# A change to a kernel

A Trainium2 kernel in raw Bass. Each change is traced through the code before it is run; then its result is given, and at the end why.

## The inputs

From the reference program:

~~~python
D_MODEL = 1024
BATCH = 1
SEQ = 128
DEPTH = 1
DEC_BATCH = 1
DEC_SEQ = 512
PAST_LEN = 128
GRID_W = 64
N_DIFF_HEADS = 4
DIFF_HEAD_DIM = 64
ATT_WIDTH = N_DIFF_HEADS * 2 * DIFF_HEAD_DIM
N_FOURIER_GROUPS = 4
FOURIER_GROUP_DIM = 128
FOURIER_WIDTH = N_FOURIER_GROUPS * FOURIER_GROUP_DIM
MIX_WIDTH = ATT_WIDTH + FOURIER_WIDTH
IN_WIDTH = 3 * ATT_WIDTH + FOURIER_WIDTH
ROPE_BASE = 10000.0
Q_BLOCK = 128
N_PEER_HEADS = 8
PEER_KEY_DIM = 256
N_KEYS = 128
N_EXPERTS = N_KEYS * N_KEYS
PEER_TOPK = 16
TOKEN_BLOCK = 128
EPS = 1e-6
kernel_name = "hybrid_diffattn_fnet_peer_dit_step"
_drawn_inputs = setup_inputs
def setup_inputs(seed: int = 0) -> dict:
    key = jax.random.key(seed)
    ks = jax.random.split(key, 24)
    f32 = jnp.float32
    nrm = lambda k, shp, sc: jax.random.normal(k, shp, f32) * sc
    D = D_MODEL
    cshape = (DEC_BATCH, DEPTH, PAST_LEN, N_DIFF_HEADS, 2 * DIFF_HEAD_DIM)
    return {
        "x_prompt": nrm(ks[0], (BATCH, SEQ, D), 1.0),
        "x_sample": nrm(ks[1], (DEC_BATCH, DEC_SEQ, D), 1.0),
        "cache_k": nrm(ks[2], cshape, 1.0),
        "cache_v": nrm(ks[3], cshape, 1.0),
        "c": nrm(ks[4], (DEC_BATCH, D), 1.0),
        "c_ctx": nrm(ks[5], (D,), 1.0),
        "w_mod": nrm(ks[6], (DEPTH, D, 6 * D), D ** -0.5),
        "b_mod": nrm(ks[7], (DEPTH, 6 * D), 0.01),
        "norm1_g": 1.0 + nrm(ks[8], (DEPTH, D), 0.05),
        "w_in": nrm(ks[9], (DEPTH, D, IN_WIDTH), D ** -0.5),
        "lam_q1": nrm(ks[10], (DEPTH, DIFF_HEAD_DIM), 0.1),
        "lam_k1": nrm(ks[11], (DEPTH, DIFF_HEAD_DIM), 0.1),
        "lam_q2": nrm(ks[12], (DEPTH, DIFF_HEAD_DIM), 0.1),
        "lam_k2": nrm(ks[13], (DEPTH, DIFF_HEAD_DIM), 0.1),
        "subln_g": 1.0 + nrm(ks[14], (DEPTH, 2 * DIFF_HEAD_DIM), 0.05),
        "w_fourier": nrm(ks[15], (DEPTH, N_FOURIER_GROUPS, FOURIER_GROUP_DIM, FOURIER_GROUP_DIM), FOURIER_GROUP_DIM ** -0.5),
        "w_out": nrm(ks[16], (DEPTH, MIX_WIDTH, D), MIX_WIDTH ** -0.5),
        "norm2_g": 1.0 + nrm(ks[17], (DEPTH, D), 0.05),
        "w_query": nrm(ks[18], (DEPTH, D, N_PEER_HEADS * PEER_KEY_DIM), D ** -0.5),
        "sub_keys": nrm(ks[19], (DEPTH, N_PEER_HEADS, 2, N_KEYS, PEER_KEY_DIM // 2), (PEER_KEY_DIM // 2) ** -0.5),
        "expert_u": nrm(ks[20], (DEPTH, N_EXPERTS, D), D ** -0.5),
        "expert_v": nrm(ks[21], (DEPTH, N_EXPERTS, D), 0.5),
        "final_g": 1.0 + nrm(ks[22], (D,), 0.05),
    }
def setup_inputs(seed=0):
    import zlib
    import numpy as np
    out = dict(_drawn_inputs(seed))
    spreads = {}
    factors = {'lam_q1': 5.712}
    for name, (base, spread) in spreads.items():
        noise = np.random.default_rng([zlib.crc32(name.encode()), seed]).standard_normal(out[name].shape)
        drawn = base * np.exp(spread * noise) if base else spread * noise
        out[name] = __import__('jax').numpy.asarray(drawn.astype(out[name].dtype))
    for name, factor in factors.items():
        out[name] = (out[name] * factor).astype(out[name].dtype)
    return out
~~~

## The kernel

This version passes the check below. Parts that the changes do not touch are left out, as marked.

~~~python
import math
from contextlib import ExitStack
import numpy as np
import concourse.bass as bass
from concourse import mybir
ds = bass.ds
P = 128
D = 1024
KD = D // P
NBLK = 5
NSMP = 4
H = 4
DH = 64
# ... lines 14 to 19 stand in the diff
PH = 8
TOPK = 16
NCAND = 80
NKEY = 128
SLOTS = PH * TOPK
LAM_INIT = 0.8 - 0.6 * math.exp(-0.3 * 0)
EPS = 1e-6
NEG = -3.0e38
WRING = 3
# ... lines 29 to 31 left out
PAIRS = NB1 // 2
SPARSE = (4, 0)
RPB = 4
RR = 8
SEG = NB1 // 4
ORDER = (1, 2, 3, 4, 0)
FIN = (4, 0, 1, 2, 3)
QUAD = 4
# ... lines 40 to 50 stand in the diff
                jobs.append((("headT", c, b - 1), "act"))
            if b == 0 and turned:
                jobs.append((("headT", turned, NBLK - 1), "act"))
    jobs += [(("fold", 0), "act"), (("fold", 1), "dve")]
    units = [(s, g) for s in range(2) for g in range(4)]
    for i, u in enumerate(units):
        jobs += [(("fcos",) + u, "act"), (("fsin",) + u, "dve")]
        if i:
            jobs.append((("fmix",) + units[i - 1], "act"))
    jobs.append((("fmix",) + units[-1], "act"))
    return jobs
def _phase2_jobs():
    jobs = []
    for b in range(NBLK):
        jobs += [(("merge", b, half), "dve") for half in range(2)]
    for b in range(NBLK):
        jobs += [(("h2T", b, half), "act") for half in range(2)]
    def query(b, g):
        return [(("query", b, g), "act"), (("score", b, g), "dve")]
    jobs += query(ORDER[0], 0) + query(ORDER[0], 1)
    for n, b in enumerate(ORDER):
        jobs += query(b, 2) + query(b, 3)
        if n + 1 < NBLK:
            jobs += query(ORDER[n + 1], 0) + query(ORDER[n + 1], 1)
    return jobs
class Banks:
    def __init__(self, jobs, nbanks):
        self.pos = {name: n for n, (name, _) in enumerate(jobs)}
        self.who = [w for _, w in jobs]
        self.nbanks = nbanks
        self.total = len(jobs)
# ... lines 82 to 85 left out
def program(nc, xall, condT, w_mod, b_mod, norm1_g, w_in, lam4, subln_g, w_fourier, w_out, norm2_g,
# ... lines 87 to 92 left out
    with ctx:
# ... lines 94 to 98 left out
        ones = sb("ones", [1, 32])
# ... lines 100 to 116 left out
        XO, G2O, MO, BO, WO, CO = 0, 5120, 7168, 13312, 18432, 35840
        ARENA = 51200
        with ExitStack() as over:
            def laid(name, shape, dt):
                return over.enter_context(nc.sbuf_tensor(name, shape, dt))
            HT_lo = laid("HT_lo", [P, KD, NBLK * P], f32r)
            over_gap = laid("over_gap", [P, BO - G2O], f32)
            HT_hi = laid("HT_hi", [P, KD, NBLK * P], f32r)
            w_lo = laid("w_lo", [P, WRING, KD, NC], f32r)
            w_hi = laid("w_hi", [P, KD, NC], f32r)
        arena = sb("arena", [P, WO])
        with nc.sbuf_tensor("arena_w", [P, ARENA - WO], f32) as arena_w:
            pass
        def cutout(lo, n, rows=slice(0, P)):
            return arena[rows, lo:lo + n] if lo < WO else arena_w[rows, lo - WO:lo - WO + n]
# ... lines 132 to 136 left out
        chunk = cutout(WO, WRING * KD * NC).rearrange("p (r k n) -> p r k n", r=WRING, k=KD)
        H1 = cutout(WO + WRING * KD * NC, 5120).rearrange("p (b d) -> p b d", b=NBLK)
        H2 = [cutout(BO, D)] + [cutout(WO + (MOD_CH + IN_CH) % WRING * KD * NC + b * D, D) for b in range(NSMP)]
        mixT = cutout(WO + WRING * KD * NC, 5120).rearrange("p (k t) -> p k t", k=KD)
        G2 = cutout(G2O, 2048).rearrange("p (c d) -> p c d", c=2)
        M = cutout(MO, 6144).rearrange("p (c w d) -> p c w d", c=2, w=3)
        SC2, SH2, G1 = range(3)
        h2T = cutout(MO, 5120).rearrange("p (k t) -> p k t", k=KD)
# ... lines 145 to 148 left out
        gbuf = cutout(WO, NKEY * P).rearrange("p (i t) -> p i t", i=NKEY)
        lhs1 = [cutout(lo + w * 512, 512).rearrange("p (t n) -> p t n", t=QUAD)
                for lo in (WO + 16384, MO + 5120) for w in range(2)]
# ... lines 152 to 180 left out
        gap = sb("gap", [P, CO - WO - 4096 - 2048 - 8 * TD - 2 * D])
        hT_hi, hT_lo = sb("hT_hi", [P, KD, TD], f32r), sb("hT_lo", [P, KD, TD], f32r)
        U_hi, U_lo = sb("U_hi", [P, 2, KD, P], f32r), sb("U_lo", [P, 2, KD, P], f32r)
        U_in = sb("U_in", [P, 2, KD, P])
        rows_mid = sb("rows_mid", [P, 2, D])
        rowr = ([cutout(BO + 1024 + r * D, D) for r in range(4)] + [rows_mid[:, r, :] for r in range(2)]
                + [rows_late[:, r, :] for r in range(2)])
        tmp2 = [U_in[:, 0].rearrange("p k n -> p (k n)"), U_in[:, 1].rearrange("p k n -> p (k n)"), V_in[:, 0]]
# ... lines 189 to 195 stand in the diff
        sig = creg[:, 14352:14368].rearrange("p (k c) -> p k c", k=KD)
        lamv = creg[:, 14368:14624].rearrange("p (w e) -> p w e", w=4)
        kT = creg[:, 0:3072].rearrange("p (h t) -> p h t", h=H)
        qT = creg[:, 3072:5632].rearrange("p (h t) -> p h t", h=H)
        V = creg[:, 5632:8704].rearrange("p (b n) -> p b n", b=6)
        WtT = creg[:, 8704:9984].rearrange("p (r s n) -> p r s n", r=2, s=5)
        ropet = creg[:, 9984:11008].rearrange("p (w n) -> p w n", w=2)
        heads = creg[:, 11008:12032].rearrange("p (r n) -> p r n", r=2)
        ropec = creg[:, 12032:12544].rearrange("p (w b e) -> p w b e", w=2, b=NSMP)
        ktc = creg[:, 13312:13824]
        F = creg[:, 9984:12544].rearrange("p (b n) -> p b n", b=NBLK)
        dftC = creg[:, 12544:12928].rearrange("p (m n) -> p m n", m=3)
        att = creg[:, 12544:13056]
        squares = creg[:, 9984:10496]
        fold = creg[:, 13824:14848].rearrange("p (m g n) -> p m g n", m=2, g=4)
        wf = creg[:, 14848:15360].rearrange("p (g n) -> p g n", g=4)
        x1_d = nc.dram_tensor("x1_scratch", (NBLK * P, D), f32, kind="Internal").ap()
        gates_d = nc.dram_tensor("gates_scratch", (NB1, P, TD), f32, kind="Internal").ap()
        h2_d = nc.dram_tensor("h2_scratch", (P, D), f32, kind="Internal").ap()
        ps = ctx.enter_context(nc.psum_tensor("ps", [P, 8, NC], f32))
        s_x = sem("s_x"); s_cond = sem("s_cond"); s_const = sem("s_const"); s_bmod = sem("s_bmod")
        s_gbc = sem("s_gbc"); s_kc = sem("s_kc"); s_vc = sem("s_vc"); s_rope = sem("s_rope")
        s_dft = sem("s_dft"); s_wq = sem("s_wq"); s_keys = sem("s_keys"); s_fing = sem("s_fing")
        s_chunk = [sem(f"s_chunk{i}") for i in range(WRING)]
# ... lines 220 to 225 left out
        s_rows = sem("s_rows"); s_bc = sem("s_bc")
        s_sq1 = sem("s_sq1"); s_var1 = sem("s_var1"); s_rstd1 = sem("s_rstd1"); s_h1 = sem("s_h1"); s_mod2 = sem("s_mod2")
        s_scores = sem("s_scores"); s_amax = sem("s_amax"); s_exp = sem("s_exp"); s_w = sem("s_w")
        s_wT = sem("s_wT"); s_wTc = sem("s_wTc"); s_pv = sem("s_pv"); s_praw = sem("s_praw"); s_asq = sem("s_asq"); s_avar = sem("s_avar")
# ... lines 230 to 238 left out
        s_uin = [sem(f"s_uin{i}") for i in range(2)]
        s_vin = [sem(f"s_vin{i}") for i in range(2)]
        s_gin = [sem(f"s_gin{i}") for i in range(2)]
        s_uhi = sem("s_uhi"); s_ulo = sem("s_ulo"); s_vhi = sem("s_vhi"); s_vlo = sem("s_vlo")
        s_a = sem("s_a"); s_ge = sem("s_ge"); s_c = sem("s_c"); s_chi = sem("s_chi"); s_clo = sem("s_clo")
        s_v = sem("s_v"); s_h2out = sem("s_h2out"); s_h2in = sem("s_h2in")
        s_row = [sem(f"s_row{i}") for i in range(RR)]
# ... lines 246 to 251 stand in the diff
        IN_ORDER = {"k": 0, "q": 1, "v": 2, "f": 3}
        IN_COL = {"q": 0, "k": 1, "v": 2, "f": 3}
        w_mod_v = w_mod.rearrange("(k p) n -> p k n", p=P)
        w_in_v = w_in.rearrange("(k p) n -> p k n", p=P)
        w_out_v = w_out.rearrange("(k p) n -> p k n", p=P)
        dftS = chunk[:, DFT_C % WRING].rearrange("p (m s) n -> p m s n", m=2)
        w_query_v = w_query.rearrange("(k p) n -> p k n", p=P)
        UNITS = [(b, h) for b in range(NBLK) for h in range(H)]
        block = ctx.enter_context(nc.Block())
        @block.sync
        def _(sp):
            for i in range(CHUNKS):
                if i == 1:
# ... lines 265 to 275 stand in the diff
                    c = i - OUT_C
                    src = w_out_v[:, :, c * NC:(c + 1) * NC]
                sp.dma_start(chunk[:, i % WRING], src).then_inc(s_chunk[i % WRING], 16)
                if i == DFT_C - 1:
                    sp.wait_ge(s_h1, NBLK)
                    sp.dma_start(dftC, dft_ch_d).then_inc(s_dft, 16)
                    sp.dma_start(wf, w_fourier).then_inc(s_dft, 16)
# ... lines 283 to 345 left out
            for n, b in enumerate(FIN):
# ... lines 347 to 350 left out
        def _(pool):
# ... lines 352 to 355 left out
            def spread_mod(j):
                pool.wait_ge(s_rows, j + 1)
                part, half = j // 2, j % 2
                for q in range(4):
                    c = q % 2
                    cols = slice(half * NC + q // 2 * HC, half * NC + (q // 2 + 1) * HC)
                    if part < 2:
                        dst = M1[:, c, 1 - part, cols]
                    else:
                        dst = G2[:, c, cols] if part == 5 else M[:, c, {2: G1, 3: SH2, 4: SC2}[part], cols]
                    pool.partition_broadcast(dst, rows[32 * q:32 * q + 1, j % 2, :], P).then_inc(s_bc, 1)
            for j in range(4):
                spread_mod(j)
            pool.wait_ge(s_bc, 16)
# ... lines 370 to 372 left out
            for j in range(4, MOD_CH):
                spread_mod(j)
            pool.wait_ge(s_bc, 4 * MOD_CH)
# ... lines 376 to 381 left out
            def stage_rows(k, i, g, count):
                at = (2 * i + g) * RR
                src = idx[:, k, at:at + RR] if isinstance(i, int) else idx[:, k, ds(at, RR)]
                pool.tensor_copy(idxn[:, g, :], src).then_inc(s_ix, 1)
# ... lines 386 to 408 left out
            for n, (table, k) in enumerate(((expert_u, 1), (expert_v, 0), (expert_v, 1))):
                with pool.Fori(0, SLOTS // 16) as i:
                    sixteen(table, k, i, (n + 1) * SLOTS // RR)
            for n, b in enumerate(FIN):
# ... lines 413 to 415 left out
        def _(act):
            act.dma_start(cond[:, :, :], condT).then_inc(s_cond, 16)
            act.dma_start(bmod, b_mod).then_inc(s_bmod, 16)
# ... lines 419 to 421 left out
            act.dma_start(gbc[:, 0, :], norm1_g.unsqueeze(0).broadcast_to([P, D])).then_inc(s_gbc, 16)
            act.dma_start(gbc[:, 1, :], norm2_g.unsqueeze(0).broadcast_to([P, D])).then_inc(s_gbc, 16)
# ... lines 424 to 428 left out
            act.activation(lam[:, 2:4], lam[:, 0:2], ACT.Exp).then_inc(s_lamexp, 1)
            act.wait_ge(s_x, 16)
            for b in range(NBLK):
                if b:
                    act.wait_ge(s_sq1, b)
                act.activation(junk, X[:, b], ACT.Square, accum_out=ss[:, b:b + 1]).then_inc(s_sq1, 1)
            def bank1(*name):
# ... lines 436 to 459 stand in the diff
                        act.wait_ge(s_fill1, B1.pos[("hT", k // 2, 1)] + 1)
                    else:
                        act.wait_ge(s_wused, KD * (ci - 1) + k + 1)
                    act.copy(w_hi[:, k, :], chunk[:, i % WRING, k, :]).then_inc(s_whi, 1)
            for b in range(NBLK):
# ... lines 465 to 472 stand in the diff
                            act.wait_ge(s_fill1, B1.pos[("headT", "k", NBLK - 1)] + 1)
                            act.wait_ge(s_out, 16)
                        act.copy(heads[:, 0, :], bank1("z", c, 0)).then_inc(s_act1, 1)
                        if ci == 0:
                            act.wait_ge(s_act1, B1.emptied(B1.pos[("z", "k", 0)])[1])
                            act.dma_start(state_k, heads[:, 0, :]).then_inc(s_out, 16)
                    else:
                        dst = kT if c == "k" else qT
                        at = (b - 1) * P if c == "q" or b == 1 else b * P
# ... lines 482 to 498 stand in the diff
            units = [(s, g) for s in range(2) for g in range(4)]
            def mix_out(u):
                s, g = u
                src = bank1("fmix", s, g)
                if s == 0:
                    act.copy(mixT[:, 4 + g, 0:P], src[:, 0:P]).then_inc(s_act1, 1)
                else:
                    act.copy(mixT[:, 4 + g, P:NBLK * P], src).then_inc(s_act1, 1)
            for i, u in enumerate(units):
                w = NC if u[0] else P
                src = bank1("fcos", *u)
                act.copy(fstage[:, i % 2, 0, 0:w], src[:, 0:w]).then_inc(s_act1, 1)
# ... lines 511 to 515 left out
            def exps(i):
                b, h = UNITS[i]
                for m in range(2):
# ... lines 519 to 524 left out
                    act.activation(dst, ps[:, 2 * m:2 * m + z_, 0:n_], ACT.Exp, bias=amax[:, i % 2, m:m + 1],
# ... lines 526 to 540 left out
                act.copy(att, ps[:, 6, :]).then_inc(s_praw, 1)
                act.wait_ge(s_praw, b + 1)
                for h in range(H):
                    ins = act.activation(squares[:, h * P:(h + 1) * P], att[:, h * P:(h + 1) * P], ACT.Square,
                                         accum_out=ss4[:, 0, h:h + 1])
                ins.then_inc(s_asq, 1)
            def att_out(b):
                act.wait_ge(s_attT, b + 1)
# ... lines 549 to 554 stand in the diff
                    exps(i + 1)
                if i < len(UNITS):
                    weights_out(i)
                if i % H == 0 and i:
                    att_squares(i // H - 1)
                if i % H == 2 and i > H:
                    att_out(i // H - 1)
# ... lines 562 to 569 left out
            for b in range(NBLK):
                for half in range(2):
                    src = bank2("h2T", b, half).rearrange("p (k t) -> p k t", k=4)
                    act.copy(h2T[:, 4 * half:4 * half + 4, b * P:(b + 1) * P], src).then_inc(s_act2, 1)
            def one_hot(q):
# ... lines 575 to 580 left out
                act.activation(lhs1[q % LR], lhs1[q % LR], ACT.Relu, bias=1.0, scale=-1.0).then_inc(s_lhs1, 1)
# ... lines 582 to 606 left out
            for n, b in enumerate(ORDER):
# ... lines 608 to 655 left out
            for n, b in enumerate(FIN):
# ... lines 657 to 660 left out
        def _(dve):
            steps = [0]
            def link(ins):
                steps[0] += 1
                ins.then_inc(s_step, 1)
                dve.wait_ge(s_step, steps[0])
            dve.wait_ge(s_setp, 1)
            dve.tensor_copy(places[:, :], iota[:, 0:TOPK])
            link(dve.memset(sil[:, :, :, :], 0.0))
            dve.memset(ones[:, :], 1.0).then_inc(s_set, 1)
            dve.wait_ge(s_exps, 1)
            link(dve.tensor_scalar(sig, sig, 1.0, None, ALU.add))
            link(dve.reciprocal(sig, sig))
            dve.tensor_tensor(sil[:, :, :, 0], cond[:, :, :], sig, ALU.mult).then_inc(s_sil, 1)
            dve.wait_ge(s_const, 48)
            link(dve.tensor_tensor(lamv[:, 0:2, :], lamv[:, 0:2, :], lamv[:, 2:4, :], ALU.mult))
            dve.tensor_reduce(lam[:, 0:2], lamv[:, 0:2, :], AX.X, ALU.add).then_inc(s_lamsum, 1)
            dve.wait_ge(s_lamexp, 1)
            link(dve.tensor_tensor(lam[:, 4:5], lam[:, 3:4], lam[:, 2:3], ALU.subtract))
            link(dve.tensor_scalar(lam[:, 5:6], lam[:, 4:5], -LAM_INIT, None, ALU.add))
            dve.tensor_scalar(lam[:, 7:8], gsub[:, :], 1.0 - LAM_INIT, None, ALU.mult).then_inc(s_lam, 1)
            dve.wait_ge(s_sq1, NBLK)
            dve.tensor_scalar(ss[:, :], ss[:, :], 1.0 / D, EPS, ALU.mult, ALU.add).then_inc(s_var1, 1)
            dve.wait_ge(s_bc, 16)
            dve.wait_ge(s_gbc, 32)
            for c in range(2):
                link(dve.scalar_tensor_tensor(out=M1[:, c, 0, :], in0=M1[:, c, 0, :], scalar=1.0,
                                              in1=gbc[:, 0, :], op0=ALU.add, op1=ALU.mult))
            dve.wait_ge(s_rstd1, 1)
            for b in range(NBLK):
                c = min(b, 1)
# ... lines 692 to 702 stand in the diff
                return ps[:, i % 8, :]
            def rope(c, b, count):
                z = bank1("z", c, b)
                if b >= 2:
                    dve.wait_ge(s_fill1, B1.pos[("headT", c, b - 2)] + 1)
                elif c == "q":
                    dve.wait_ge(s_fill1, B1.pos[("headT", "k", 3)] + 1)
                if count:
# ... lines 711 to 716 left out
                cos = ropec[:, 0, b - 1, :].unsqueeze(1).broadcast_to([P, 8, DH])
                sin = ropec[:, 1, b - 1, :].rearrange("p (u w e) -> p u w e", u=2, w=2)
                dve.tensor_tensor(t0, zg, cos, ALU.mult)
                for w in range(2):
                    sw = sin[:, :, w, :].unsqueeze(1).broadcast_to([P, 8, 2, 16])
                    ins = dve.tensor_tensor(t1[:, :, :, w, :], zu[:, :, :, 1 - w, :], sw, ALU.mult)
                steps[0] += 1
                ins.then_inc(s_step, 1)
# ... lines 725 to 731 stand in the diff
                                      ALU.subtract).then_inc(s_wlo, 1)
            for b in range(NBLK):
                for half in range(2):
                    dve.wait_ge(s_hthi, 2 * b + half + 1)
                    at = (slice(None), slice(4 * half, 4 * half + 4), slice(b * P, (b + 1) * P))
                    dve.tensor_tensor(HT_lo[at], ps[:, B1.pos[("hT", b, half)] % 8, :].rearrange("p (k t) -> p k t", k=4),
                                      HT_hi[at].bitcast(f32), ALU.subtract).then_inc(s_dve1, 1)
            weights_low(0)
            dve.wait_ge(s_rope, 32)
            count = 2 * NBLK
            for ci, c in enumerate(("k", "q")):
# ... lines 743 to 752 stand in the diff
            for i, u in enumerate(units):
                w = NC if u[0] else P
                src = bank1("fsin", *u)
                if i >= 2:
                    dve.wait_ge(s_fill1, B1.pos[("fmix",) + units[i - 2]] + 1)
                dve.tensor_copy(fstage[:, i % 2, 1, 0:w], src[:, 0:w]).then_inc(s_dve1, 1)
            dve.wait_ge(s_lam, 1)
# ... lines 760 to 768 left out
            def combine(i):
# ... lines 770 to 772 left out
                link(dve.reciprocal(asum[:, i % 2, :], asum[:, i % 2, :]))
                dve.tensor_tensor(asum[:, i % 2, 1:2], asum[:, i % 2, 1:2], lam[:, 5:6], ALU.mult)
                if i >= 2:
                    dve.wait_ge(s_wT, i - 1)
                link(dve.tensor_scalar(Wt[:, i % 2, 0:n_], probs[:, i % 2, 0, 0:n_], asum[:, i % 2, 0:1], None, ALU.mult))
                dve.scalar_tensor_tensor(out=Wt[:, i % 2, 0:n_], in0=probs[:, i % 2, 1, 0:n_], scalar=asum[:, i % 2, 1:2],
                                         in1=Wt[:, i % 2, 0:n_], op0=ALU.mult, op1=ALU.add).then_inc(s_w, 1)
            def att_var(b):
                dve.wait_ge(s_asq, b + 1)
                dve.tensor_scalar(ss4[:, 0, :], ss4[:, 0, :], 1.0 / P, EPS, ALU.mult, ALU.add).then_inc(s_avar, 1)
            def att_norm(b):
                dve.wait_ge(s_arstd, b + 1)
                a = att.rearrange("p (h e) -> p h e", h=H)
                dve.tensor_tensor(a, a, ss4[:, 1, :].unsqueeze(2).broadcast_to([P, H, P]), ALU.mult).then_inc(s_att, 1)
# ... lines 787 to 798 left out
                dve.wait_ge(s_fill2, i + 1)
                return ps[:, i % 4, :]
            def make_h2(b):
                c = min(b, 1)
                dve.wait_ge(s_sq2, b + 1)
                dve.tensor_scalar(ss[:, b:b + 1], ss[:, b:b + 1], 1.0 / D, EPS, ALU.mult, ALU.add).then_inc(s_var2, 1)
                dve.wait_ge(s_rstd2, b + 1)
# ... lines 806 to 811 stand in the diff
                for half in range(2):
                    cols = slice(half * NC, (half + 1) * NC)
                    src = bank2("merge", b, half)
                    dve.tensor_tensor(H2[b][:, cols], src, M[:, c, G1, cols], ALU.mult).then_inc(s_dve2, 1)
                    dve.wait_ge(s_dve2, B2.emptied(B2.pos[("merge", b, half)])[1])
                    dve.tensor_tensor(X[:, b, cols], X[:, b, cols], H2[b][:, cols], ALU.add).then_inc(s_x1, 1)
                if b:
# ... lines 819 to 829 left out
            def key_tops(b, g, bd=0, share=(0, 0, 0)):
# ... lines 831 to 834 left out
                for c, (hh, w) in enumerate(chains):
# ... lines 836 to 841 left out
                for c, (hh, w) in enumerate(chains):
# ... lines 843 to 845 left out
                for c, (hh, w) in enumerate(chains):
# ... lines 847 to 851 left out
            def pair_tops(g, bd=0, share=(0, 0, 0)):
                hs = slice(2 * g, 2 * g + 2)
                dve.tensor_tensor(cand[:, :, 0:16], best[:, hs, 0, 0:1].broadcast_to([P, 2, 16]),
                                  best[:, hs, 1, :], ALU.add)
                dve.tensor_tensor(cand[:, :, 72:80], best[:, hs, 0, 8:16],
                                  best[:, hs, 1, 0:1].broadcast_to([P, 2, 8]), ALU.add)
                sums = note(dve.tensor_tensor(cand[:, :, 16:72].rearrange("p h (i j) -> p h i j", i=7),
                                              best[:, hs, 0, 1:8].unsqueeze(3).broadcast_to([P, 2, 7, 8]),
                                              best[:, hs, 1, 0:8].unsqueeze(2).broadcast_to([P, 2, 7, 8]), ALU.add))
# ... lines 861 to 879 left out
            def select(n, bd=0, share=(0, 0, 0, 0)):
                b = ORDER[n]
                link(dve.tensor_copy(gsum[:, 1, :], top[:, :, 0]))
# ... lines 883 to 885 left out
                link(dve.tensor_copy(idxf.rearrange("p h w j -> p (h w j)"), besti[:, :, :, :].rearrange("p h w j -> p (h w j)")))
                dve.tensor_scalar(posb[:, :, :], pos[:, :, :], 3, None, ALU.logical_shift_right)
                link(dve.tensor_scalar(pos[:, :, :], pos[:, :, :], 7, None, ALU.bitwise_and))
                link(dve.scalar_tensor_tensor(out=far, in0=flat(posb), scalar=9.0, in1=flat(pos),
                                              op0=ALU.is_equal, op1=ALU.mult))
                dve.tensor_scalar(rowf, flat(posb), -1.0, 0.0, ALU.add, ALU.max)
                dve.tensor_scalar(colf, flat(posb), 1.0, 8.0, ALU.is_equal, ALU.mult)
                link(dve.tensor_tensor(lowf, flat(pos), far, ALU.subtract))
                dve.tensor_tensor(ranks[:, 0, :], rowf, far, ALU.add)
                link(dve.tensor_tensor(ranks[:, 1, :], colf, lowf, ALU.add))
                if bd:
                    dve.wait_ge(s_selfill, bd)
                for w in range(2):
                    gate_quads(bd, share[2 * w])
                    link(dve.tensor_tensor(onehot, ranks[:, w, :].unsqueeze(2).broadcast_to([P, SLOTS, TOPK]),
                                           places[:, :].unsqueeze(1).broadcast_to([P, SLOTS, TOPK]), ALU.is_equal))
                    o4 = onehot.rearrange("p (h s) j -> p h s j", h=PH)
                    eqs = note(dve.tensor_tensor(o4, o4, idxf[:, :, w, :].unsqueeze(2).broadcast_to([P, PH, TOPK, TOPK]), ALU.mult))
                    gate_quads(bd, share[2 * w + 1])
                    dve.wait_ge(s_step, eqs)
                    for n_ in (8, 4, 2):
                        link(dve.tensor_tensor(onehot[:, :, 0:n_], onehot[:, :, 0:n_], onehot[:, :, n_:2 * n_], ALU.add))
                    link(dve.tensor_tensor(sel[:, w, :], onehot[:, :, 0], onehot[:, :, 1], ALU.add))
                dve.tensor_copy(sel1[:, n % 2, :], sel[:, 1, :])
                if b in SPARSE:
                    dve.scalar_tensor_tensor(out=idx[:, SPARSE.index(b), :], in0=sel[:, 0, :], scalar=float(NKEY), in1=sel[:, 1, :],
                                             op0=ALU.mult, op1=ALU.add).then_inc(s_idx, 1)
            def gate_weights(n):
                b = ORDER[n]
                dve.wait_ge(s_gexp, n + 1)
                link(dve.tensor_reduce(gsum[:, 0, :], top[:, :, :], AX.X, ALU.add))
                link(dve.reciprocal(gsum[:, 0, :], gsum[:, 0, :]))
                dve.tensor_tensor(gates[:, min(b, 1), :].rearrange("p (h j) -> p h j", h=PH), top[:, :, :],
                                  gsum[:, 0, :].unsqueeze(2).broadcast_to([P, PH, TOPK]), ALU.mult).then_inc(s_gate, 1)
            def gate_rows(b, p):
# ... lines 921 to 925 left out
                for t in range(QUAD):
                    at = p * QUAD + t
                    ins = dve.tensor_scalar(rhs1[q % RR1][:, t, :], iota[:, :], selT[:, b % 2, 0, at:at + 1],
                                            selT[:, b % 2, 1, at:at + 1], ALU.is_equal, ALU.mult)
# ... lines 930 to 952 left out
            dve.tensor_scalar(downb, iota[:, :], -1.0, None, ALU.mult)
            link(dve.memset(onesb, 0.0))
            dve.memset(onesb[0:1, :], 1.0)
            for n, b in enumerate(ORDER):
# ... lines 957 to 959 left out
            def experts(i, last, row):
                for j in range(2):
# ... lines 962 to 964 left out
                    dve.tensor_tensor(act_t[:, j], act_t[:, j], gate_in[:, j], ALU.mult).then_inc(s_c, 1)
# ... lines 966 to 975 left out
            def dot_row(k):
                def go(i, q):
# ... lines 978 to 980 left out
                    at = (i - 16 * k) * 8 + q
                    dst = dots[:, k, at:at + 1] if isinstance(at, int) else dots[:, k, ds(at, 1)]
                    dve.scalar_tensor_tensor(out=rowr[q], in0=rowr[q], scalar=1.0, in1=h2row[k],
                                             op0=ALU.mult, op1=ALU.mult, accum_out=dst).then_inc(s_used, 1)
                return go
            def add_row(k):
                def go(i, q):
                    dve.wait_ge(s_row[q], 16 * (i + 1))
                    dve.wait_ge(s_used, i * 8 + q)
                    at = (i - 32 - 16 * k) * 8 + q
                    c = dots[:, k, at:at + 1] if isinstance(at, int) else dots[:, k, ds(at, 1)]
                    dve.scalar_tensor_tensor(out=accS[:, k], in0=rowr[q], scalar=c, in1=accS[:, k],
                                             op0=ALU.mult, op1=ALU.add).then_inc(s_used, 1)
                return go
            def coefs(k):
                dve.wait_ge(s_gelu, k + 1)
                dve.tensor_tensor(dots[:, k, :], dots[:, k, :], gates[:, 1 - k, :], ALU.mult).then_inc(s_coef, 1)
                dve.wait_ge(s_coef, k + 1)
            def residual(n):
# ... lines 1000 to 1002 left out
                if b in SPARSE:
# ... lines 1004 to 1006 left out
                    link(dve.tensor_tensor(a, a, G2[:, min(b, 1), :], ALU.mult))
                else:
                    dve.wait_ge(s_v, NB1)
                    a = tmp2[b - 1]
                    link(dve.tensor_tensor(a.rearrange("p (h d) -> p h d", h=2), ps[:, 2 * b:2 * b + 2, :],
                                           G2[:, 1, :].rearrange("p (h d) -> p h d", h=2), ALU.mult))
                dve.tensor_tensor(XF[:, b], XF[:, b], a, ALU.add).then_inc(s_x2, 1)
            def norm3(n):
# ... lines 1015 to 1018 left out
                dve.tensor_scalar(ss[:, b:b + 1], ss[:, b:b + 1], 1.0 / D, EPS, ALU.mult, ALU.add).then_inc(s_var3, 1)
                dve.wait_ge(s_rstd3, n + 1)
                dve.scalar_tensor_tensor(out=XF[:, b], in0=XF[:, b], scalar=rstd[:, b:b + 1], in1=fing,
                                         op0=ALU.mult, op1=ALU.mult).then_inc(s_y, 1)
# ... lines 1023 to 1047 left out
        def _(pe):
            def bank1(*name):
                i = B1.pos[name]
                if i >= 8:
                    who, n = B1.emptied(i - 8)
                    pe.wait_ge(s_act1 if who == "act" else s_dve1, n)
                return ps[:, i % 8, :]
            def chunk_ready(i):
                pe.wait_ge(s_chunk[i % WRING], 16 * (i // WRING + 1))
# ... lines 1057 to 1076 stand in the diff
            for h in range(H):
                last = nc.tensor.transpose(out[:, h * P:(h + 1) * P], ktc[:, h * P:(h + 1) * P], ident[:, :])
            last.then_inc(s_fill1, 1)
            for b in range(NBLK):
                pe.wait_ge(s_h1, b + 1)
                for half in range(2):
                    out = bank1("hT", b, half)
                    for k in range(4):
                        last = nc.tensor.transpose(out[:, k * P:(k + 1) * P],
# ... lines 1086 to 1092 stand in the diff
                pe.wait_ge(s_dve1, B1.emptied(B1.pos[("hT", b, 1)])[1])
                tok = slice(b * P, (b + 1) * P)
                for k in range(KD):
                    if b == 0:
                        pe.wait_ge(s_wlo, KD * IN_ORDER[c] + k + 1)
                    nc.tensor.matmul(out, HT_hi[:, k, tok], w_hi[:, k, :], start=(k == 0), stop=False)
                    last = nc.tensor.matmul(out, HT_lo[:, k, tok], w_hi[:, k, :], start=False, stop=False)
                    if b == NBLK - 1:
                        last.then_inc(s_wused, 1)
                    last = nc.tensor.matmul(out, HT_hi[:, k, tok], w_lo[:, i % WRING, k, :],
                                            start=False, stop=(k == KD - 1))
                last.then_inc(s_fill1, 1)
                if b == NBLK - 1:
                    pe.wait_ge(s_fill1, B1.pos[("z", c, b)] + 1)
                    pe.nop().then_inc(s_chunk_used, 1)
            def headT(c, b):
                out = bank1("headT", c, b)
                who, n = B1.emptied(B1.pos[("z", c, b)])
                pe.wait_ge(s_act1 if who == "act" else s_dve1, n)
# ... lines 1112 to 1118 stand in the diff
                        headT(c, b - 1)
                    if b == 0 and turned:
                        headT(turned, NBLK - 1)
            pe.wait_ge(s_dft, 32)
            chunk_ready(DFT_C)
            for m in range(2):
                nc.tensor.matmul(bank1("fold", m), dftC[:, 2 * m, :], wf, start=True, stop=True).then_inc(s_fill1, 1)
            units = [(s, g) for s in range(2) for g in range(4)]
            def fourier_pos(u):
                s, g = u
                for m, name in enumerate(("fcos", "fsin")):
                    out = bank1(name, s, g)
                    fcols = slice(g * P, (g + 1) * P)
# ... lines 1132 to 1137 left out
            def fourier_ch(u):
                s, g = u
                i = units.index(u)
                w = NC if s else P
# ... lines 1142 to 1147 left out
            for i, u in enumerate(units):
# ... lines 1149 to 1153 left out
            pe.nop().then_inc(s_chunk_used, 1)
# ... lines 1155 to 1157 left out
            def scores(i):
                b, h = UNITS[i]
                for m in range(2):
                    if i:
                        pe.wait_ge(s_exp, 2 * (i - 1) + m + 1)
                    part = slice(DH * m, DH * m + DH)
# ... lines 1164 to 1218 left out
            chunk_ready(OUT_C)
            chunk_ready(OUT_C + 1)
            for b in range(NBLK):
                for half in range(2):
                    out = bank2("merge", b, half)
                    for k in range(KD):
                        last = nc.tensor.matmul(out, mixT[:, k, b * P:(b + 1) * P], chunk[:, (OUT_C + half) % WRING, k, :],
                                                start=(k == 0), stop=(k == KD - 1))
# ... lines 1227 to 1235 left out
            def query(b, g, j):
# ... lines 1237 to 1239 left out
                for k in range(KD):
                    last = nc.tensor.matmul(out[:, j * P:(j + 1) * P], wq[:, k, c:c + P] if k < 7 else wq7[:, c:c + P],
                                            h2T[:, k, b * P:(b + 1) * P],
                                            start=(k == 0), stop=(k == KD - 1))
# ... lines 1244 to 1256 left out
            def selT_fill(b):
# ... lines 1258 to 1261 left out
                for w, src in enumerate((sel[:, 0, :], gates[:, 1, :])):
                    last = nc.tensor.transpose(out[:, w * P:(w + 1) * P], src, ident[:, :])
# ... lines 1264 to 1295 left out
            for n, b in enumerate(ORDER):
# ... lines 1297 to 1313 left out
            def scores_u(n, j, first):
# ... lines 1315 to 1317 left out
                for k in range(KD):
                    last = products3(ps[:, j, 0:TD], U_hi[:, j, k, :], U_lo[:, j, k, :],
                                     hT_hi[:, k, :], hT_lo[:, k, :], k == 0, k == KD - 1)
                last.then_inc(s_a, 1)
            def sums_v(n, j, start, stop):
                pe.wait_ge(s_clo, n + 1)
                pe.wait_ge(s_vlo, n + 1)
                for b in range(NDEN):
                    tok = slice(b * P, (b + 1) * P)
                    for half in range(2):
                        col = slice(half * NC, (half + 1) * NC)
# ... lines 1329 to 1346 left out
def _constants():
# ... lines 1348 to 1354 left out
    sign = np.concatenate([-np.ones(16), np.ones(16)] * 2).astype(np.float32)
# ... lines 1356 to 1365 left out
def kernel(**inputs):
# ... lines 1367 to 1370 left out
    arrays = {
        "xall": np.concatenate([g["x_prompt"].reshape(P, D), g["x_sample"].reshape(NSMP * P, D)]),
        "condT": np.stack([g["c_ctx"].reshape(D), g["c"].reshape(D)]).reshape(2, KD, P).transpose(2, 1, 0),
        "w_mod": g["w_mod"][0], "b_mod": g["b_mod"], "norm1_g": g["norm1_g"][0], "w_in": g["w_in"][0],
# ... lines 1375 to 1379 left out
        "expert_uT": g["expert_u"][0].reshape(NB1, P, KD, P).transpose(0, 3, 2, 1), "expert_v": g["expert_v"][0], "final_g": g["final_g"],
        "cache_k": g["cache_k"].reshape(P, NC), "cache_v": g["cache_v"].reshape(P, NC),
# ... lines 1382 to 1386 left out
    args = [nc.dram_tensor(f"in_{k}", v.shape, f32, kind="ExternalInput").ap() for k, v in arrays.items()]
    outs = {"y": (NBLK * P, D), "state_k": (P, NC), "state_v": (P, NC)}
    args += [nc.dram_tensor(f"out_{k}", s, f32, kind="ExternalOutput").ap() for k, s in outs.items()]
# ... lines 1390 to 1394 left out
~~~

## The check

Each version is built for the chip and then run in the instruction-level simulator with its race detector on. The run must end, and the outputs must be finite and agree with the reference within bounds. A version can fail by a data race, a semaphore race, a deadlock, NaN or inf, wrong values, a read of memory that it has not written, or a refusal by the build. The simulator fills memory that was never written with NaN and refuses most reads of bytes that still belong to an earlier tile.

## Change 1, to the kernel above

~~~diff
--- before.py
+++ after.py
@@ -14,6 +14,7 @@
 NC = 512
 HC = NC // 2
 MOD_CH = 12
+MOD_FIRST = 6
 IN_CH = 4
 OUT_CH = 2
 KEYS_S = 640
@@ -40,11 +41,21 @@
 QUADS = P // QUAD
 HALFQ = QUADS // 2
 LR, RR1 = 4, 4
+def mods_ahead(ci):
+    return [MOD_FIRST + 2 * (ci - 1) + w for w in range(2)]
+def chunk_order():
+    order = [("mod", j) for j in range(MOD_FIRST)]
+    for ci in range(IN_CH):
+        order += [("mod", j) for j in mods_ahead(ci)] if ci else []
+        order.append(("in", ci))
+    return {name: i for i, name in enumerate(order)}
 def _phase1_jobs():
-    jobs = [(("mod", j), "act") for j in range(MOD_CH)]
+    jobs = [(("mod", j), "act") for j in range(MOD_FIRST)]
     jobs.append((("keyT", "cache"), "act"))
     jobs += [(("hT", b, half), "dve") for b in range(NBLK) for half in range(2)]
-    for c, turned in (("k", None), ("q", "k"), ("v", "q"), ("f", None)):
+    for ci, (c, turned) in enumerate((("k", None), ("q", "k"), ("v", "q"), ("f", None))):
+        if ci:
+            jobs += [(("mod", j), "act") for j in mods_ahead(ci)]
         for b in range(NBLK):
             jobs.append((("z", c, b), "dve" if c in ("k", "q") and b else "act"))
             if b and c in ("k", "q"):
@@ -189,7 +200,8 @@
         creg = cutout(CO, 15360)
         bmod = cutout(CO, 6144, slice(0, 1))
         gbc = creg[:, 6144:8192].rearrange("p (w d) -> p w d", w=2)
-        rows = creg[:, 8192:8704].rearrange("p (r n) -> p r n", r=2)
+        rows = creg[:, 8704:9216].rearrange("p (r n) -> p r n", r=2)
+        bmod_late = cutout(WO + WRING * KD * NC + 4096, 1024, slice(0, 1))
         M1 = creg[:, 9216:13312].rearrange("p (c w d) -> p c w d", c=2, w=2)
         sil = creg[:, 13824:14336].rearrange("p (k c m) -> p k c m", k=KD, c=2)
         cond = creg[:, 14336:14352].rearrange("p (k c) -> p k c", k=KD)
@@ -246,6 +258,7 @@
         s_used = sem("s_used"); s_gelu = sem("s_gelu"); s_coef = sem("s_coef")
         s_x2 = sem("s_x2"); s_sq3 = sem("s_sq3"); s_var3 = sem("s_var3"); s_rstd3 = sem("s_rstd3"); s_y = sem("s_y")
         s_step = sem("s_step"); s_setp = sem("s_setp")
+        CHUNK = chunk_order()
         DFT_C = MOD_CH + IN_CH
         OUT_C = DFT_C + 1
         CHUNKS = OUT_C + OUT_CH
@@ -265,11 +278,10 @@
                     sp.dma_start(X, xall.rearrange("(b p) d -> p b d", p=P)).then_inc(s_x, 16)
                 if i >= WRING:
                     sp.wait_ge(s_chunk_used, i - WRING + 1)
-                if i < MOD_CH:
-                    src = w_mod_v[:, :, i * NC:(i + 1) * NC]
-                elif i < DFT_C:
-                    c = [IN_COL[x] for x in ("k", "q", "v", "f")][i - MOD_CH]
-                    src = w_in_v[:, :, c * NC:(c + 1) * NC]
+                if i < DFT_C:
+                    kind, at = list(CHUNK)[i]
+                    c = at if kind == "mod" else [IN_COL[x] for x in ("k", "q", "v", "f")][at]
+                    src = (w_mod_v if kind == "mod" else w_in_v)[:, :, c * NC:(c + 1) * NC]
                 elif i == DFT_C:
                     src = dft_seq_d
                 else:
@@ -436,24 +448,25 @@
                 i = B1.pos[name]
                 act.wait_ge(s_fill1, i + 1)
                 return ps[:, i % 8, :]
-            for j in range(MOD_CH):
+            def mod_out(j):
                 src = bank1("mod", j)
                 if j >= 2:
                     act.wait_ge(s_bc, 4 * (j - 1))
                 act.copy(rows[:, j % 2, :], src[:, 0:HC]).then_inc(s_rows, 1)
                 act.wait_ge(s_rows, j + 1)
                 act.nop().then_inc(s_act1, 1)
+            for j in range(MOD_FIRST):
+                mod_out(j)
             def heads_out(name, dst):
                 act.activation(dst, bank1(*name).rearrange("p (h t) -> p h t", h=H), ACT.Copy,
                                scale=DH ** -0.5 if name[1] == "q" else 1.0).then_inc(s_act1, 1)
-            act.wait_ge(s_mod2, 1)
             act.wait_ge(s_h1, NBLK)
             act.dma_start(ropec[:, 0], cos_d).then_inc(s_rope, 16)
             act.dma_start(ropec[:, 1], sin_d).then_inc(s_rope, 16)
             act.dma_start(V[:, 1, :], cache_v).then_inc(s_vc, 16)
             heads_out(("keyT", "cache"), kT[:, :, P:2 * P])
             def weights_high(ci):
-                i = MOD_CH + ci
+                i = CHUNK["in", ci]
                 act.wait_ge(s_chunk[i % WRING], 16 * (i // WRING + 1))
                 for k in range(KD):
                     if ci == 0:
@@ -465,8 +478,15 @@
                 for half in range(2):
                     src = bank1("hT", b, half).rearrange("p (k t) -> p k t", k=4)
                     act.copy(HT_hi[:, 4 * half:4 * half + 4, b * P:(b + 1) * P], src).then_inc(s_hthi, 1)
+            act.dma_start(bmod_late, b_mod[:, 8 * NC:10 * NC]).then_inc(s_bmod, 16)
             weights_high(0)
+            def between(ci):
+                mod_out(mods_ahead(ci)[0])
+                weights_high(ci)
+                mod_out(mods_ahead(ci)[1])
             for ci, c in enumerate(("k", "q")):
+                if ci:
+                    between(1)
                 for b in range(NBLK):
                     if b == 0:
                         if ci:
@@ -482,17 +502,18 @@
                         heads_out(("headT", c, b - 1), dst[:, :, at:at + P])
                     if b == 0 and ci:
                         heads_out(("headT", "k", NBLK - 1), kT[:, :, 5 * P:6 * P])
-                    if b == NBLK - 1:
-                        weights_high(ci + 1)
+            between(2)
+            act.dma_start(bmod_late, b_mod[:, 10 * NC:12 * NC]).then_inc(s_bmod, 16)
             for b in range(NBLK):
                 vb = 0 if b == 0 else b + 1
+                if b == 2:
+                    act.wait_ge(s_mod2, 1)
                 act.copy(V[:, vb, :], bank1("z", "v", b)).then_inc(s_act1, 1)
                 if b == 0:
                     act.wait_ge(s_act1, B1.emptied(B1.pos[("z", "v", 0)])[1])
                     act.dma_start(state_v, V[:, 0, :]).then_inc(s_out, 16)
                     heads_out(("headT", "q", NBLK - 1), qT[:, :, 4 * P:5 * P])
-                if b == NBLK - 2:
-                    weights_high(3)
+            between(3)
             for b in range(NBLK):
                 act.copy(F[:, b, :], bank1("z", "f", b)).then_inc(s_act1, 1)
             act.copy(fold[:, 0], bank1("fold", 0).rearrange("p (g n) -> p g n", g=4)).then_inc(s_act1, 1)
@@ -549,6 +570,7 @@
                 act.activation(mixT[:, 0:4, b * P:(b + 1) * P], ps[:, 7, :].rearrange("p (h t) -> p h t", h=H),
                                ACT.Copy, scale=lam[:, 7:8]).then_inc(s_mix, 1)
             act.wait_ge(s_lam, 1)
+            act.wait_ge(s_bc, 4 * MOD_CH)
             exps(0)
             for i in range(len(UNITS) + 3):
                 if i + 1 < len(UNITS):
@@ -692,11 +714,6 @@
                 link(dve.scalar_tensor_tensor(out=H1[:, b], in0=X[:, b], scalar=rstd[:, b:b + 1],
                                               in1=M1[:, c, 0, :], op0=ALU.mult, op1=ALU.mult))
                 dve.tensor_tensor(H1[:, b], H1[:, b], M1[:, c, 1, :], ALU.add).then_inc(s_h1, 1)
-            dve.wait_ge(s_bc, 4 * MOD_CH)
-            for c in range(2):
-                link(dve.scalar_tensor_tensor(out=M[:, c, SC2, :], in0=M[:, c, SC2, :], scalar=1.0,
-                                              in1=gbc[:, 1, :], op0=ALU.add, op1=ALU.mult))
-            dve.nop().then_inc(s_mod2, 1)
             def bank1(*name):
                 i = B1.pos[name]
                 dve.wait_ge(s_fill1, i + 1)
@@ -725,7 +742,7 @@
                 dve.wait_ge(s_step, steps[0])
                 dve.tensor_tensor(out, ropet[:, 0, :], ropet[:, 1, :], ALU.add).then_inc(s_dve1, 1)
             def weights_low(ci):
-                slot = (MOD_CH + ci) % WRING
+                slot = CHUNK["in", ci] % WRING
                 for k in range(KD):
                     dve.wait_ge(s_whi, KD * ci + k + 1)
                     dve.tensor_tensor(w_lo[:, slot, k, :], chunk[:, slot, k, :], w_hi[:, k, :].bitcast(f32),
@@ -743,10 +760,14 @@
                 for b in range(1, NBLK):
                     if b == 2 and c == "k":
                         dve.wait_ge(s_out, 16)
-                    if b == NBLK - 1:
-                        weights_low(ci + 1)
                     rope(c, b, count)
                     count += 1
+                weights_low(ci + 1)
+            dve.wait_ge(s_bc, 4 * 10)
+            for c in range(2):
+                link(dve.scalar_tensor_tensor(out=M[:, c, SC2, :], in0=M[:, c, SC2, :], scalar=1.0,
+                                              in1=gbc[:, 1, :], op0=ALU.add, op1=ALU.mult))
+            dve.nop().then_inc(s_mod2, 1)
             weights_low(3)
             dve.tensor_copy(fold[:, 1], bank1("fold", 1).rearrange("p (g n) -> p g n", g=4)).then_inc(s_dve1, 1)
             units = [(s, g) for s in range(2) for g in range(4)]
@@ -806,6 +827,7 @@
                 link(dve.scalar_tensor_tensor(out=H2[b], in0=X[:, b], scalar=rstd[:, b:b + 1],
                                               in1=M[:, c, SC2, :], op0=ALU.mult, op1=ALU.mult))
                 dve.tensor_tensor(H2[b], H2[b], M[:, c, SH2, :], ALU.add).then_inc(s_h2, 1)
+            dve.wait_ge(s_bc, 4 * MOD_CH)
             for b in range(NBLK):
                 c = min(b, 1)
                 dve.wait_ge(s_xr[b], 16)
@@ -1057,20 +1079,25 @@
             pe.wait_ge(s_sil, 1)
             pe.wait_ge(s_set, 1)
             pe.wait_ge(s_bmod, 16)
-            for j in range(MOD_CH):
+            def modulation(j):
                 out = bank1("mod", j)
-                chunk_ready(j)
+                i = CHUNK["mod", j]
+                chunk_ready(i)
                 for k in range(KD):
                     for q in range(4):
                         last = nc.tensor.matmul(out[32 * q:32 * q + 32, 0:HC], sil[:, k, q % 2, :],
-                                                chunk[:, j % WRING, k, q // 2 * HC:(q // 2 + 1) * HC],
+                                                chunk[:, i % WRING, k, q // 2 * HC:(q // 2 + 1) * HC],
                                                 start=(k == 0), stop=False)
                 last.then_inc(s_chunk_used, 1)
+                if j >= 8:
+                    pe.wait_ge(s_bmod, 32 if j < 10 else 48)
                 for q in range(4):
-                    at = j * NC + q // 2 * HC
-                    last = nc.tensor.matmul(out[32 * q:32 * q + 32, 0:HC], ones[:, :], bmod[:, at:at + HC],
-                                            start=False, stop=True)
+                    at = q // 2 * HC
+                    bias = bmod[:, j * NC + at:j * NC + at + HC] if j < 8 else bmod_late[:, j % 2 * NC + at:j % 2 * NC + at + HC]
+                    last = nc.tensor.matmul(out[32 * q:32 * q + 32, 0:HC], ones[:, :], bias, start=False, stop=True)
                 last.then_inc(s_fill1, 1)
+            for j in range(MOD_FIRST):
+                modulation(j)
             pe.wait_ge(s_const, 48)
             pe.wait_ge(s_kc, 16)
             out = bank1("keyT", "cache")
@@ -1086,7 +1113,7 @@
                                                    H1[:, b, (4 * half + k) * P:(4 * half + k + 1) * P], ident[:, :])
                     last.then_inc(s_fill1, 1)
             def z(c, b):
-                i = MOD_CH + IN_ORDER[c]
+                i = CHUNK["in", IN_ORDER[c]]
                 out = bank1("z", c, b)
                 if b == 0:
                     chunk_ready(i)
@@ -1112,7 +1139,9 @@
                 for h in range(H):
                     last = nc.tensor.transpose(out[:, h * P:(h + 1) * P], heads[:, b % 2, h * P:(h + 1) * P], ident[:, :])
                 last.then_inc(s_fill1, 1)
-            for c, turned in (("k", None), ("q", "k"), ("v", "q"), ("f", None)):
+            for ci, (c, turned) in enumerate((("k", None), ("q", "k"), ("v", "q"), ("f", None))):
+                for j in mods_ahead(ci) if ci else ():
+                    modulation(j)
                 for b in range(NBLK):
                     z(c, b)
                     if b and c in ("k", "q"):
~~~

### Trace

1. Hunks in order.
- `MOD_FIRST = 6`; `mods_ahead`, `chunk_order`; `_phase1_jobs` moves mods 6..11, two ahead of each of q, v, f. This alters bank positions and ring order.
- `rows` moves from creg 8192 to 8704; `bmod_late` is new, row 0, 1024 words.
- SP picks its source through `CHUNK`.
- ACT: `mod_out`, the `s_mod2` wait moved, `between(ci)`, two `bmod_late` DMAs on `s_bmod`, a new `s_bc` wait before `exps(0)`.
- DVE: the SC2 block goes after the q ropes with `s_bc` 40; `weights_low` slot and place; `s_bc` 48 before merge.
- PE: `modulation(j)` with `CHUNK` slots and late bias; `z` index; interleaved loop.

2. Ring order. `mods_ahead` gives 6,7 / 8,9 / 10,11. CHUNK is mod0..5 = 0..5, in0 = 6, mod6,7 = 7,8, in1 = 9, mod8,9 = 10,11, in2 = 12, mod10,11 = 13,14, in3 = 15, so DFT stays 16 in slot 1. PE increments `s_chunk_used` in exactly that order: on the last weight matmul of each mod, and by a nop after `pe.wait_ge(s_fill1, ...)` for each z. SP at i=9 waits for 7, so in0 (slot 0) is finished. All four "in" chunks use slot 0; `weights_high`, `weights_low` and `z` all use `CHUNK["in", ...] % WRING`. At i=9 ACT and PE want `s_chunk[0]` at 64, for chunks 0,3,6,9. The counts agree.

3. Bank positions. mods 0..5; keyT 6; hT 7..16; z k0 17, z k1 18, headT k0 19, up to z k4 24, headT k3 25; mod6 26, mod7 27; z q0 28, headT k4 29, on to headT q3 37; mod8 38, mod9 39; z v0 40, headT q4 41, z v1..v4 42..45; mod10,11 46,47; z f 48..52. The PE loop emits the same sequence. ACT empties 26, 27 in `between(1)`, then 28, 29; 38, 39 in `between(2)`, then 40, 41, 42..45; then 46, 47, 48... Its `s_act1` count is therefore in job order. The total is unchanged, so fold and later positions keep their banks.

4. Does `act.nop().then_inc(s_act1, 1)` now overtake an unfinished ACT increment, such as headT k3's? The PSUM page of the Trainium skill warns that a nop's increment is not a completion signal. Before it stands `act.wait_ge(s_rows, j + 1)`, met only by the rows copy, which is behind headT k3 on a strict-FIFO engine. That wait settles it.

5. Deadlock around q. PE mod6 (bank 2) needs pos 18, z k1 by DVE; mod7 needs headT k0. ACT, after headT k3, runs `mod_out(6)`: fill 27 and `s_bc` 20, which is spread(4). Then `weights_high(1)` wants `s_wused` 1..8 from z k4 and chunk 9. DVE runs rope(k,4), then `weights_low(1)` on `s_whi` 9..16. PE z q0 wants `s_wlo` 9 onward and pos 20 (DVE). None of these points back to z q0. `mod_out(7)` follows and wants `s_bc` 24; PE first needs it at pos 31. No cycle.

6. Around v and f. mod8 needs pos 30 and `s_bmod` 32, whose DMA was issued before `weights_high(0)`. ACT: mod_out(8), `weights_high(2)`, mod_out(9) with `s_bc` 32. DVE: `weights_low(2)` precedes `dve.wait_ge(s_bc, 4 * 10)`, so z v0 is not held by SC2; `s_bc` 40 needs only rows 9. ACT stops at b==2 of v for `s_mod2`; DVE supplies it after spread(9), which needs nothing from V[3]. Then mod10 (pos 38 emptied), `s_bmod` 48 from a DMA issued before the V loop, `weights_high(3)`, `weights_low(3)`, z f0. This runs through.

7. Who owns the bytes of `bmod`? It spans creg row 0, 0..6144. kT is 0..3072 (mods 0..5), qT 3072..5632, V[0] 5632..6144. The cache write to kT follows the keyT fill, behind mods 0..5 on PE, whose matmuls complete in order. mods 6,7 read 3072..4096; the first qT write waits for headT q0, position 31, after 27. From mod 8 on, `bmod_late` is read instead. No overwritten bias is read.

8. `bmod_late` is 18432+12288+4096 = 34816..35840, i.e. H1 block 4, row 0. w_hi covers 30720..34816 and ends exactly there. H1[4] was last read by the hT(4,·) transposes; ACT issues the DMA after `bank1("hT", 4, 1)` waited for them. Columns: j=8 → 0, j=9 → 512, matching `b_mod[:, 8 * NC:10 * NC]`. The reload is issued after mod_out(9) saw fill 40, so the bias matmuls of 8 and 9 have finished. mixT (up to 35840) is written only from fmix on, after mod11. The operand is `[1, 256]` at partition 0 against `ones` `[1, 32]`, the same form as `bmod`.

9. `s_bmod` values: 16, 32, 48. The second DMA is issued after hT fills that follow PE's wait for 16; the third after mod 9's fill, which follows the waits for 32. No two of these DMAs are in flight across one wait, so partial counts cannot mix.

10. `rows` at 8704..9216. M1 starts at 9216 and V[5] ends at 8704, so neither overlaps. WtT starts at 8704; its writes come from attention weights, downstream of exps, and `act.wait_ge(s_bc, 4 * MOD_CH)` stands before `exps(0)`. The line that copies into WtT is left out, but it needs Wt, which needs probs.

11. gbc: row 0 is 6144..7168 and row 1 is 7168..8192. V[1] (cache) and V[2] touch only row 0, done by `s_h1` 5. V[3] is written at b=2, behind `s_mod2`; the nop giving it follows the last `link`, which waited. ropec and heads lie over M1, also covered by `s_h1`. Removing the early `s_mod2` wait therefore leaves no access open.

12. sil at 13824..14336 lives longer. ktc ends at 13824, dftC ends at 12928, wf starts at 14848. fold[0] overwrites sil only after the fold fill, behind mod11 on PE. M and G2 (5120..13312) lie under `over_gap`, clear of HT_lo and HT_hi.

13. `s_bc` 40 covers parts 0..4, so SC2 is complete (j=8,9); rows of j=10 need only `s_bc` 36, but the pool broadcasts stay in program order on one queue. G1 and SH2 are earlier; G2 has 48 before merge. Pool's lines after its own 48 wait are left out; they now start later, and the printed consumers of plausible products come in attention or after.

14. Weighing: no fault found in ring, banks, waits or overlays. The riskiest new access is the second `bmod_late` DMA over bytes PE reads for mods 8 and 9, closed by mod_out(9)'s `act.wait_ge(s_fill1, i + 1)`; next is `rows` over WtT, closed by the new `s_bc` wait. The forecast is a pass, with the residual risk in the omitted Pool and buffer-layout lines.

Verdict before the run: it passes the check (chance of passing: 83 in 100).

### Result

The version passed the check. It also gave the right result on a Trainium2 chip.

## Why change 1 passed

A near version failed with a data race:

~~~text
RaceCondition: Single-core race (core 0)
WRITE(arena_w) without proper synchronization with prior op READ(arena_w) which is Pool instruction #52, but this WRITE is only synchronized with Pool instructions through #51.
Prior Instruction I-284 :  PL PartitionBroadcast wait:S[s_rows]>=11 out=[dt.float32@arena_set+5120:[[18432, 128], [1, 256]]] in=[dt.float32@arena_w_set+26112:[[32768, 1], [1, 256]]] isa_opcode=240 verify=True op_name=PartitionBroadcast _channels=128  update:S[s_bc]++1
Current Instruction I-1125 : ACT TensorCopy wait:S[s_wT]>=1 out=[dt.float32@arena_w_set+26112:[[32768, 128], [1, 128]]] in=[dt.float32@ps_set+2048:[[4096, 128], [1, 128]]]  update:S[s_wTc]++1
~~~

From that version to this one:

~~~diff
--- before.py
+++ after.py
@@ -571,4 +571,5 @@
                                ACT.Copy, scale=lam[:, 7:8]).then_inc(s_mix, 1)
             act.wait_ge(s_lam, 1)
+            act.wait_ge(s_bc, 4 * MOD_CH)
             exps(0)
             for i in range(len(UNITS) + 3):
@@ -827,4 +828,5 @@
                                               in1=M[:, c, SC2, :], op0=ALU.mult, op1=ALU.mult))
                 dve.tensor_tensor(H2[b], H2[b], M[:, c, SH2, :], ALU.add).then_inc(s_h2, 1)
+            dve.wait_ge(s_bc, 4 * MOD_CH)
             for b in range(NBLK):
                 c = min(b, 1)
~~~

It could most easily have broken where `rows` was moved. `rows` now spans creg 8704..9216, and `WtT` starts at creg 8704, so the attention weights reuse the bytes from which Pool still broadcasts the last modulation rows.

`mod_out(11)` waits only for `s_bc` 4*(11-1) = 40. That covers the broadcasts of j = 0..9. Nothing else printed before `exps` makes ACT wait for j = 10 and 11. The line that does is `act.wait_ge(s_bc, 4 * MOD_CH)`, which demands 48 before `exps(0)`.

The near version lacks that line, and its message names the pair. The earlier read is a `PartitionBroadcast` that waits for `s_rows` >= 11, so j = 10. Its source is arena_w word 26112, which is CO - WO + 8704 = 17408 + 8704, and its destination is word 5120, the start of `G2`. This is its q = 0 quarter, the 41st broadcast, Pool #52. ACT is synchronized only through #51, which fits 40 broadcasts. The later write is an ACT copy of 128 columns to the same word, evidently the first `WtT` block.

The deciding rule comes from the message: a write must be synchronized with the earlier read of its bytes. An ACT wait for 48 orders all broadcasts before the copies that follow it.

The trace in hindsight. The forecast was right. Step 10 decided it: it found `rows` and `WtT` both starting at 8704 and closed the overlap with the `s_bc` wait before `exps(0)`, the very line whose absence raced.

Recounted: mod8 at position 38, z f0 at 48, `bmod_late` at 34816..35840, `mod_out(11)` waiting for 40.

Step 14 ranked the second `bmod_late` DMA above `rows` over `WtT`; the near run shows the latter was the exposed one.

Step 10 inferred the left-out `WtT` copy, and the message shows it as an ACT copy. Step 13 left open Pool's unprinted lines; the passing run shows no fault there in the simulator, and the right result on the chip is reported separately.

To carry over. When a staging buffer is moved and its last uses are delayed, find the next owner of the new bytes and check that its engine waits for the last reader's final count; a double-buffer wait such as `4 * (j - 1)` leaves the final two rounds uncovered.
